# A change to a kernel

A Trainium2 kernel in raw Bass. Each change is traced through the code before it is run; then its result is given, and at the end why.

## The inputs

From the reference program:

~~~python
D_MODEL = 1024
BATCH = 1
SEQ = 256
DEPTH = 2
MIX_WIDTH = D_MODEL
ATTN_WIDTH = MIX_WIDTH // 2
POOL_WIDTH = MIX_WIDTH - ATTN_WIDTH
HEAD_DIM = 64
N_HEADS = ATTN_WIDTH // HEAD_DIM
N_KV_HEADS = 2
GROUP = N_HEADS // N_KV_HEADS
KV_WIDTH = N_KV_HEADS * HEAD_DIM
WINDOW = 128
BLOCK = 128
ROT_DIM = HEAD_DIM // 4
ROPE_THETA = 500000.0
POOL_WINDOWS = (2, 4, 8, 16)
N_POOL_GROUPS = len(POOL_WINDOWS)
POOL_GROUP_WIDTH = POOL_WIDTH // N_POOL_GROUPS
IN_WIDTH = ATTN_WIDTH + 2 * KV_WIDTH + POOL_WIDTH
D_FF = ((int(np.ceil(8 * D_MODEL / 3)) + 255) // 256) * 256
N_MOD = 6
EPS = 1e-6
NEG_INF = -1e30
MLA_HEADS = 4
MLA_NOPE = 128
MLA_ROPE = 64
MLA_V = 128
MLA_Q_RANK = 384
MLA_KV_RANK = 256
MLA_ROPE_BASE = 10000.0
Q_BLOCK = 128
GLA_HEADS = 4
GLA_DK = 32
GLA_DV = 64
GLA_GATE_RANK = 16
GLA_GATE_NORM = 16.0
GLA_CHUNK = 64
RET_HEADS = 4
RET_DK = 32
RET_DV = 64
RET_CHUNK = 64
RET_ROPE_BASE = 10000.0
D_IN = sum(IN_SIZES)
D_FF_2 = 2816
CONV_W = 3
def setup_inputs(seed=0):
    out = dict(first_inputs(seed))
    for name, value in second_inputs(seed + 1).items():
        if name != "x":
            out[name + "_2"] = value
    return out
def setup_inputs(seed=0):
    import zlib
    import numpy as np
    out = dict(_drawn_inputs(seed))
    spreads = {}
    factors = {'g_pre_mix': 3.156,
     'g_pre_ffn': 2.994,
     'mla_q_norm_2': 8.0,
     'mla_kv_norm_2': 4.106,
     'mla_out_norm_2': 4.298,
     'gla_b_gate_2': 8.0,
     'gla_out_norm_2': 8.0,
     'ret_out_norm_2': 8.0,
     'ffn_norm_2': 4.291,
     'ffn_conv_b_2': 6.21,
     'final_norm_2': 2.802}
    for name, (base, spread) in spreads.items():
        noise = np.random.default_rng([zlib.crc32(name.encode()), seed]).standard_normal(out[name].shape)
        drawn = base * np.exp(spread * noise) if base else spread * noise
        out[name] = __import__('jax').numpy.asarray(drawn.astype(out[name].dtype))
    for name, factor in factors.items():
        out[name] = (out[name] * factor).astype(out[name].dtype)
    return out
~~~

## The kernel

This version passes the check below. Parts that the changes do not touch are left out, as marked.

~~~python
from contextlib import ExitStack
import numpy as np
import concourse.bass as bass
from concourse import mybir
F32 = mybir.dt.float32
F32R = mybir.dt.float32r
I32 = mybir.dt.int32
ALU = mybir.AluOpType
ACT = mybir.ActivationFunctionType
AX_X = mybir.AxisListType.X
P = 128
S = 256
D = 1024
KT = D // P
# ... lines 15 to 21 left out
HEAD_DIM = 64
ROT = 16
POOLS = (2, 4, 8, 16)
SLOT = 2048
# ... lines 26 to 31 stand in the diff
    def put(name, a):
        a = np.asarray(a, np.float32).reshape(P, -1)
        start = sum(b.shape[1] for b in parts)
        at[name] = (start, start + a.shape[1])
        parts.append(a)
    def rot_matrix(period, half):
        r = np.zeros((P, P))
        for m in range(P):
# ... lines 40 to 42 left out
            elif o < 2 * half:
# ... lines 44 to 100 left out
    (L, kind, w) for L in range(2) for w in range(2) for kind in ("shift", "scale", "gate"))}
# ... lines 102 to 130 left out
    for L in range(NL):
# ... lines 132 to 146 left out
UNITS = unit_list()
UNIT_NO = {u[0]: n for n, u in enumerate(UNITS)}
SPLITS = [u[0] for u in UNITS if u[0][0] != "ada"]
SPLIT_NO = {u: n for n, u in enumerate(SPLITS)}
def tiled(w):
    rows, cols = w.shape
# ... lines 153 to 161 left out
    for (kind, L, i), kt, cols in UNITS:
# ... lines 163 to 176 left out
        elif kind in ("qr", "qn"):
# ... lines 178 to 193 left out
    for name, tiles in VECTORS:
# ... lines 195 to 209 left out
def build(nc, counts, a_x, a_pos, a_const, const_at, a_vec, a_w, a_ink, a_whole, a_bias, a_norm, a_cnorm, a_sinks, a_gatew, a_poolw, a_c, out):
    ctx = ExitStack()
    with ctx:
# ... lines 213 to 222 left out
        def sig(name, *key, frees=None, by=1):
            s = sem(name)
            so_far[name] += by
            counts.value[(name, *key)] = so_far[name]
            if frees is not None:
                counts.freed_by[frees] = (name, *key)
            return s, by
        def due(name, *key):
            return sem(name), counts.value.get((name, *key), 1)
# ... lines 232 to 234 left out
        raw_w = sb("raw_w", [P, NRAW, SLOT])
# ... lines 236 to 246 left out
        final = raw[:, :, :].rearrange("p t s -> p (t s)").rearrange("p (b n) -> p b n", b=2)
# ... lines 248 to 256 left out
        bias, crow = shared[:, 0:1280], shared[:, 0:640]
# ... lines 258 to 261 left out
        c_row = sb("c_row", [P, D])
# ... lines 263 to 267 left out
        poolw = sb("poolw", [P, 2, 4, P])
        ssq = sb("ssq", [P, 2, 2])
# ... lines 270 to 274 left out
        tmp = sb("tmp", [P, 512])
# ... lines 276 to 280 left out
        pos_f = start[:, 514:516]
        ang = start[:, 528:544]
        turns = start[:, 544:576].rearrange("p (i s) -> p i s", i=2)
        turn_no, part = start[:, 576:592], start[:, 592:608]
# ... lines 285 to 291 stand in the diff
                                               ("probT", 6 * 512, F32), ("pooled", 1024, F32))
        qk = qk[:, :].rearrange("p (t s) -> p t s", t=5)
        tok = tok[:, :].rearrange("p (b n) -> p b n", b=2)
        prob = prob[:, :].rearrange("p (b n) -> p b n", b=6)
# ... lines 296 to 299 left out
        _, prob2, probT2 = overlay(("ctok_under", 784, F32), ("prob2", 1024, F32), ("probT2", 1536, F32))
# ... lines 301 to 323 left out
        def raw_view(unit):
            n = UNIT_NO[unit]
            return raw_w[:, n % NRAW, 0:UNITS[n][1] * UNITS[n][2]]
        def halves(unit):
            _, kt, cols = UNITS[UNIT_NO[unit]]
# ... lines 329 to 332 left out
        def cols(c):
            return slice(512 * c, 512 * (c + 1))
# ... lines 335 to 347 left out
        def ps(job):
            return psum[bank_of[job]]
        @block.tensor
        def _(pe):
# ... lines 352 to 354 left out
            def take(job, b=None):
                if b is None:
                    b = rotation[0][turn[0] % len(rotation[0])]
                    turn[0] += 1
                if occupant[b] is not None and occupant[b] in counts.freed_by:
                    pe.wait_ge(*due(*counts.freed_by[occupant[b]]))
                occupant[b] = job
                bank_of[job] = b
                return psum[b]
            stream = [0]
            def weights(unit, job):
# ... lines 366 to 370 left out
                _, kt, n = UNITS[UNIT_NO[unit]]
# ... lines 372 to 384 left out
            def product(job, unit, src, wait=None, c0=0, n=2, bank=None, between=None):
# ... lines 386 to 388 left out
                order = [(i, t) for i in range(n) for t in range(kts)] if wait is None else [(i, t) for t in range(kts) for i in range(n)]
                for i, t in order:
                    if wait is not None and i == 0:
                        wait(t)
                    if between is not None and (i, t) == (1, 0):
                        between()
                    c = c0 + P * i
                    kw = {} if wait is None or n == 1 else {"skip_group_check": True}
                    done = exact(two(b, i), [v_[:, t, c:c + P] for v_ in w], [v_[:, t, :] for v_ in src],
                                 start=(t == 0 and (i == 0 or wait is None)), stop=(t == kts - 1), **kw)
                return done.then_inc(*sig(*job))
            def tokens(o, unit, job, T, src=both, c0=0, n=256, wait=None, between=None):
                w = weights(unit, job)
                kts = UNITS[UNIT_NO[unit]][1]
                for t in range(kts):
                    if between is not None and t == kts // 2:
                        between()
                    if wait is not None:
                        wait(t)
                    done = exact(o, [half(v_[:, t, :], T) for v_ in src], [v_[:, t, c0:c0 + n] for v_ in w],
                                 start=(t == 0), stop=(t == kts - 1))
                return done
            def transposes(job, srcs):
                b = take(job)
                for i, s_ in enumerate(srcs):
# ... lines 414 to 422 stand in the diff
                return (lambda t: pe.wait_ge(*due("hid_lo", L, t))), (lambda t: t % RING), (hid_hi, hid_lo)
            def into_y(L, w, unit, T, first=False, last=False, before_last=None):
                wait, slot, src = (mixed_wait, down_wait)[w](L)
                wt = weights(unit, ("y", L, w, T, 1) if last else ("used", unit))
                for c in range(2):
                    job = ("y", L, w, T, c)
                    if first:
                        take(job, 4 * w + 2 * T + c)
                    for n in range(2):
                        t = 2 * unit[2] + n
                        if (c, n) == (1, 1) and before_last is not None:
                            before_last()
                        wait(t)
                        done = exact(ps(job)[:, :], [half(v_[:, slot(t), :], T) for v_ in src], [v_[:, n, cols(c)] for v_ in wt],
# ... lines 437 to 441 left out
            def whole_into_y(u, T, before_last=None):
                pe.wait_ge(*due(f"whole_in{u}"))
                pe.wait_ge(*(due("attn_cat", 0, u) if u < 2 else due("pool_cat", 0, u - 2)))
                for c in range(2):
                    job = ("y", 0, 0, T, c)
# ... lines 447 to 453 stand in the diff
                    if u == 1:
                        done.then_inc(*sig(*job))
                if T == 1 and u != 1:
                    done.then_inc(*sig("used_whole", u))
            def ending(L, w, one, other, front):
                N = after(L, w)
                if (L, w) == (0, 0):
# ... lines 461 to 466 left out
                    whole_into_y(1, 1, before_last=lambda: turn_norm(N, 0))
# ... lines 468 to 473 left out
                if N[0] == "final":
# ... lines 475 to 505 left out
            def attention_windowed(L):
# ... lines 507 to 530 left out
                if L == 0:
                    places = [(T, c) for c in range(3) for T in range(2)]
                    at = {0: (0, 512), 1: (512, 256), 2: (768, 512)}
# ... lines 534 to 577 left out
                def pool_products():
                    for i in range(2):
                        pe.wait_ge(*due("tok", L, 1, 2))
                        job = ("pool", L, i)
                        b = take(job)
                        for g in range(2):
                            gi = 2 * i + g
                            o = two(b, g)
                            nc.tensor.matmul(o, tok[:, 0, 768 + P * gi:768 + P * (gi + 1)], k("band", 384 * gi, 384 * gi + 256), start=True, stop=False)
                            last = nc.tensor.matmul(o[:, P:2 * P], tok[:, 1, 768 + P * gi:768 + P * (gi + 1)], k("band", 384 * gi + 256, 384 * gi + 384),
# ... lines 588 to 594 stand in the diff
                        b = take(job)
                        for g in range(2):
                            last = group(two(b, g), [(poolw[:, L, 2 * i + g, :], pooled[:, 2 * i + g, :])])
                        last.then_inc(*sig(*job))
                pe.wait_ge(*due("const_mid", 0))
                if L == 0:
# ... lines 601 to 604 left out
                    for n, (T, u) in enumerate(((0, 2), (0, 3), (1, 2), (1, 3)), 1):
# ... lines 606 to 643 left out
            def attention_mixed(L):
# ... lines 645 to 675 left out
                for T in range(2):
                    take(("vm", L, T))
                    tokens(ps(("vm", L, T))[:, :], ("ukv", L, 0), ("vm", L, T), T, src=ckv, c0=512, n=512).then_inc(*sig("vm", L, T))
# ... lines 679 to 758 left out
            def feed_forward(L):
                def turn_back(T):
                    pe.wait_ge(*due("gtok", L, T))
                    for f in range(2):
                        b = take(("gu", L, f)) if T == 0 else ps(("gu", L, f))
                        for h in range(2):
                            done = nc.tensor.transpose(b[:, 256 * h + P * T:256 * h + P * (T + 1)], gtok[:, T, 256 * f + P * h:256 * f + P * (h + 1)],
# ... lines 766 to 771 left out
                for kind, _, i in ffn_units(L)[2:-2]:
# ... lines 773 to 779 left out
                if L + 1 == NL:
                    following = None
                elif L + 1 < 2:
                    following = front("in0", ("mix", L + 1), L + 1, [("in", L + 1, 0), ("in", L + 1, 1)])
# ... lines 784 to 789 stand in the diff
            for T in range(2):
                turn_norm(("mix", 0), T)
            for L in range(NL):
                if L < 2:
                    attention_windowed(L)
                else:
                    attention_mixed(L)
                last = [("wo", L, i) for i in ((0, 1) if L < 2 else (3, 2))]
                ending(L, 0, *last, front("gt", ("ffn", L), L, [("gu", L, 0), ("gu", L, 1)]))
# ... lines 799 to 810 stand in the diff
                if unit == ("gu", 1, 8):
                    sp.wait_ge(*due("smax", 1, 5))
                    sp.wait_ge(*due("poolw", 1, 1))
                    sp.dma_start(const[:, const_mid:], a_const[:, const_late:]).then_inc(*sig("const_late", 0, by=16))
# ... lines 815 to 822 stand in the diff
                    sp.dma_start(whole[u].rearrange("p t c -> p (t c)"), a_whole[u, :, :]).then_inc(*sig(f"whole_in{u}", by=16))
                for kk in INK_AFTER.get(unit, ()):
                    sp.dma_start(ink[kk], a_ink[kk, :, :]).then_inc(*sig(f"ink_in{kk}", by=16))
            for T in range(2):
                for c in range(2):
                    sp.wait_ge(*due("normed", ("final", 0), T, c))
                    sp.dma_start(out[:, T, cols(c)], final[:, T, cols(c)]).then_inc(*sig("stored", T, c, by=16))
            sp.wait_ge(*due("stored", 1, 1))
        @block.gpsimd
        def _(pool):
            steps = [0]
            def step(ins):
                steps[0] += 1
                ins.then_inc(*sig("pool_step", steps[0]))
                pool.wait_ge(*due("pool_step", steps[0]))
# ... lines 838 to 854 left out
            def load(dst, src, n, name, *key):
                pool.dma_start(dst, src.to_broadcast([P, n])).then_inc(*sig(name, *key, by=16))
            def row_out(L, kind, w):
                n = ROWS[(L, kind, w)]
                pool.wait_ge(*due("modcol", L, kind, w))
                pool.dma_start(mod_rows[n, :].rearrange("(t p) -> p t", p=P), modcol[:, n, :], allow_slow_non_contiguous=True).then_inc(
                    *sig("row_out", n, by=16))
            def row_back(L, kind, w):
# ... lines 863 to 865 left out
                load(rows[:, slot, :], mod_rows[n:n + 1, :], D, f"row{slot}", L, kind, w)
# ... lines 867 to 869 left out
            def plain_row(N):
                row, (_, n) = norm_row(N)
                load(row, a_norm[n:n + 1, :], D, "row2" if N[0] == "ffn" else "row1", "norm", N)
            def sinks_in(L):
                pool.wait_ge(*due("sinks_in", 0))
                pool.wait_ge(*due("tr", ("mix", L), 1, 1))
                for n in range(6):
                    nh, w1, at = (2, 257, 4 * (n // 2) + 2 * (n % 2)) if n < 4 else (4, 129, 4 * (n - 4))
                    pr = prob[:, n, 0:nh * w1].rearrange("p (h k) -> p h k", h=nh)
                    last = nc.gpsimd.tensor_scalar(pr[:, :, w1 - 1], sinks[:, L, at:at + nh], -1.0, None, ALU.mult)
# ... lines 880 to 896 stand in the diff
            plain_row(("mix", 2))
            plain_row(("ffn", 2))
            pool.wait_ge(*due("tok", 1, 1, 2))
            load(crow, a_cnorm[0:1, :], 640, "crow_in", 2)
            pool.wait_ge(*due("normed", ("mix", 2), 1, 1))
            plain_row(("mix", 3))
            pool.wait_ge(*due("normed", ("ffn", 2), 1, 1))
            pool.wait_ge(*due("cat_raw", 2, 5))
            load(crow, a_cnorm[1:2, :], 640, "crow_in", 3)
            plain_row(("ffn", 3))
            pool.wait_ge(*due("normed", ("mix", 3), 1, 1))
            plain_row(("final", 0))
        @block.scalar
# ... lines 910 to 920 stand in the diff
                if m < 2:
                    sc.wait_ge(*due("in", 0, 1, 2))
                elif m < NSPLIT:
                    sc.wait_ge(*due("used_whole", 2))
                if m >= NSPLIT:
                    sc.wait_ge(*due(*counts.last_use.get(SPLITS[m - NSPLIT], ("none",))))
                for i in parts:
                    cut = halves(unit)[i]
                    nc.scalar.activation(hi_w[:, m % NSPLIT, cut], raw_view(unit)[:, cut], ACT.Identity).then_inc(*sig("hi_w", unit, i))
            def squares(key, T, c, wait, src):
                sc.wait_ge(*wait)
                nc.scalar.activation(junk[:, :], src, ACT.Square, accum_out=ssq[:, T, c:c + 1]).then_inc(*sig("squared", *key, T, c))
                if c == 0:
                    sc.wait_ge(*due("squared", *key, T, 0))
                    nc.scalar.activation(sbias[:, T, :], ssq[:, T, 0:1], ACT.Identity, bias=k("eps"), scale=1.0 / D).then_inc(*sig("sbias", *key, T))
            def root(name, key, T, i):
                sc.wait_ge(*due("sbias", *key, T))
                sc.wait_ge(*due("squared", *key, T, 1))
                r = tok_rstd[:, T, i:i + 1]
                nc.scalar.activation(r, ssq[:, T, 1:2], ACT.Ln, bias=sbias[:, T, :], scale=1.0 / D).then_inc(*sig("mean_log", *key, T))
# ... lines 941 to 957 left out
                    copy(("tr", N, T, c), in_hi[:, 4 * c:4 * c + 4, P * T:P * (T + 1)], by_tile(ps(("tr", N, T, c))), "in_hi", N, T, c, frees=False)
# ... lines 959 to 981 left out
            def row_in(L, kind, w):
                slot = ("gate", "scale", "shift").index(kind)
                for c in range(2):
                    copy(("spread", L, kind, w, c), rows[:, slot, cols(c)], ps(("spread", L, kind, w, c))[:, :], "row", L, kind, w, c)
            def by_tile(bank):
                return bank[:, :].rearrange("p (t s) -> p t s", s=P)
            def copy(job, dst, src, name, *key, frees=True, **kw):
                sc.wait_ge(*due(*job))
                return nc.scalar.activation(dst, src, ACT.Identity, **kw).then_inc(*sig(name, *key, frees=job if frees else None))
            def round_cat(L, tiles):
                for t in tiles:
# ... lines 993 to 999 stand in the diff
                r = tok_rstd[:, :, 1]
                nc.scalar.activation(r, ssq[:, :, 0], ACT.Ln, bias=k("eps"), scale=1.0 / D).then_inc(*sig("mean_log", N, 1))
                sc.wait_ge(*due("mean_log", N, 1))
                nc.scalar.activation(r, r, ACT.Exp, scale=-0.5).then_inc(*sig("rstd", N, 1))
                for T in range(2):
                    for c in range(2):
                        copy(("tr", N, T, c), raw[:, 4 * c:4 * c + 4, P * T:P * (T + 1)], by_tile(ps(("tr", N, T, c))), "turned", T, c)
                sc.preload_act_table_set("silu_and_others")
# ... lines 1008 to 1010 left out
                sc.preload_act_table_set("natural_log_exp_and_others")
            def attention_windowed(L):
                def qk_in(T, c):
                    dst = qk[:, 0:4, P * T:P * (T + 1)] if c == 0 else qk[:, 4, P * T:P * (T + 1)]
                    src = by_tile(ps(("qkT", L, T, c))) if c == 0 else ps(("qkT", L, T, c))[:, 0:P]
                    copy(("qkT", L, T, c), dst, src, "qk_in", L, T, c)
                def probT_in(n):
                    copy(("probT", L, n), probT[:, n, :], ps(("probT", L, n))[:, :], "probT_in", L, n)
                def exps(n):
                    nh, w = (2, 257) if n < 4 else (4, 129)
                    sc.wait_ge(*due("smax", L, n))
                    for i in range(nh):
                        last = nc.scalar.activation(prob[:, n, w * i:w * i + w], prob[:, n, w * i:w * i + w], ACT.Exp,
                                                    bias=smax[:, n, i:i + 1], scale=-1.0, accum_out=ssum[:, n, i:i + 1])
# ... lines 1025 to 1032 left out
                def pooled_in():
                    for i in range(2):
                        copy(("pool", L, i), pooled[:, 2 * i:2 * i + 2, :].rearrange("p t s -> p (t s)"), ps(("pool", L, i))[:, :], "pooled", L, i)
                def pool_whole():
                    for i in range(2):
                        sc.wait_ge(*due("poolw", 0, i))
                        for g in range(2):
                            t = 4 + 2 * i + g
                            last = nc.scalar.activation(raw[:, t, :], ps(("poolw", 0, i))[:, 256 * g:256 * (g + 1)], ACT.Identity,
                                                        scale=v("pool_scale0", 2 * i + g))
                        last.then_inc(*sig("pool_cat", 0, i, frees=("poolw", 0, i)))
                def pool_hi(i):
                    sc.wait_ge(*due("poolw", L, i))
                    for g in range(2):
                        t = 4 + 2 * i + g
                        last = nc.scalar.activation(in_hi[:, t, :], ps(("poolw", L, i))[:, 256 * g:256 * (g + 1)], ACT.Identity,
                                                    scale=v(f"pool_scale{L}", 2 * i + g))
                    last.then_inc(*sig("pool_hi", L, i))
                if L == 0:
                    qk_in(0, 0)
                    qk_in(1, 0)
# ... lines 1054 to 1062 stand in the diff
                    exps(3)
                    shares(2)
                    probT_in(0)
# ... lines 1066 to 1113 left out
            def attention_mixed(L):
# ... lines 1115 to 1120 left out
                def c_root(T):
                    sc.wait_ge(*due("csq", "z01", L, T))
                    nc.scalar.activation(cbias[:, T, :], cssq[:, T, 1:2], ACT.Identity, bias=k("eps"), scale=1.0 / 256)
                    nc.scalar.activation(c_rstd[:, T, 0:1], cssq[:, T, 0:1], ACT.Ln, bias=k("eps"), scale=1.0 / 384).then_inc(*sig("c_log", L, T, 0))
# ... lines 1125 to 1127 left out
                    nc.scalar.activation(c_rstd[:, T, 1:2], cssq[:, T, 2:3], ACT.Ln, bias=cbias[:, T, :], scale=1.0 / 256).then_inc(*sig("c_log", L, T, 1))
# ... lines 1129 to 1145 left out
                nc.scalar.activation(gk, ps(("gqk", L))[:, 256:512], ACT.Identity).then_inc(*sig("gqk_raw", L, frees=("gqk", L)))
# ... lines 1147 to 1159 left out
                def exp(n):
                    nh, w = (2, 256) if n < 2 else (4, 128)
                    sc.wait_ge(*due("smax", L, n))
                    for i in range(nh):
                        last = nc.scalar.activation(prob2[:, n % 2, w * i:w * (i + 1)], prob2[:, n % 2, w * i:w * (i + 1)], ACT.Exp,
                                                    bias=smax[:, n % 2, i:i + 1], scale=-1.0, accum_out=ssum[:, n % 2, i:i + 1])
# ... lines 1166 to 1180 left out
                nc.scalar.activation(expk, expk, ACT.Ln, bias=1.0).then_inc(*sig("lsig", L, 2))
# ... lines 1182 to 1199 left out
                for m, n in enumerate(order):
                    sc.wait_ge(*due("o_in", L, n))
                    nc.scalar.activation(head_sq[:, m, :], raw[:, 2 * n:2 * n + 2, :], ACT.Square).then_inc(*sig("hsq", L, n))
                prepare(("wo", L, 1))
                for m, n in enumerate(order):
# ... lines 1205 to 1208 left out
                    nc.scalar.activation(rstd[:, m % 2, :], ps(job)[:, :], ACT.Ln, bias=k("eps"), scale=1.0 / (64 if n >= 2 else 128)).then_inc(
# ... lines 1210 to 1216 left out
                for i in range(2):
                    sc.wait_ge(*due("gate", L, i))
                    nc.scalar.activation(gates[:, 2 * i:2 * i + 2, :].rearrange("p t s -> p (t s)"), ps(("gate", L, i))[:, :], ACT.Silu).then_inc(
# ... lines 1220 to 1225 left out
            def feed_forward(L):
# ... lines 1227 to 1230 left out
                def silu_of(f):
# ... lines 1232 to 1234 left out
                    src = ps(("gu", L, f))[:, 0:256] if L < 2 else conv[:, f % 2, :]
                    nc.scalar.activation(silu[:, f % 2, :], src, ACT.Silu).then_inc(*sig("silu", L, f))
# ... lines 1237 to 1248 left out
                for p in range(2, len(ffn_units(L)) - 2):
                    kind, _, f = units[p]
# ... lines 1251 to 1291 left out
        def _(ve):
            steps = [0]
            def step(ins):
                steps[0] += 1
                ins.then_inc(*sig("ve_step", steps[0]))
                ve.wait_ge(*due("ve_step", steps[0]))
            taken = [0]
            def in_turn(unit):
                assert UNITS[taken[0]][0] == unit, (unit, UNITS[taken[0]][0])
                taken[0] += 1
            def lo(unit, parts=(0, 1)):
# ... lines 1303 to 1307 left out
                elif m < NSPLIT:
                    ve.wait_ge(*due("used_whole", 3))
                for i in parts:
                    cut = halves(unit)[i]
                    ve.wait_ge(*due("hi_w", unit, i))
                    nc.vector.tensor_tensor(lo_w[:, m % NSPLIT, cut], raw_view(unit)[:, cut], hi_w[:, m % NSPLIT, cut].bitcast(F32),
                                            ALU.subtract).then_inc(*sig("lo_w", unit, i))
            def ada_tile(l, n, f):
# ... lines 1316 to 1321 stand in the diff
                return ins.then_inc(*sig(*(("ada", unit) if f == 1 else ("ada_first", unit))))
            def ada(l, n):
                unit = ("ada", l, n)
# ... lines 1325 to 1331 left out
            def mod_column(l, kind, w, at, a, b, dst):
                m, c = mods[:, l, at + a:at + b], v(f"ada_b{l}", at + a, b - a)
                g = v(f"g_{'post' if kind == 'gate' else 'pre'}_{'mix' if w == 0 else 'ffn'}{l}", a, b - a)
                add = nc.vector.tensor_tensor(dst, m, c, ALU.add)
                if kind == "shift":
                    return add
                step(add)
                if kind == "gate":
                    return nc.vector.tensor_tensor(dst, dst, g, ALU.mult)
                return nc.vector.scalar_tensor_tensor(dst, dst, 1.0, g, ALU.add, ALU.mult)
# ... lines 1342 to 1344 left out
            def gain(L, w, T, c):
                if L >= 2:
                    return
                if w == 0:
                    ve.wait_ge(*due("row", L, "gate", 0, c))
# ... lines 1350 to 1352 left out
                ve.wait_ge(*due("squared", L, w, T, c))
                if T == 1:
                    ve.wait_ge(*due("x", L, w, 0, c))
                nc.vector.tensor_tensor(gained[:, cols(c)], ps(job)[:, :], rows[:, 0, cols(c)], ALU.mult).then_inc(*sig("gained", *job))
            def residual(L, w, T):
                if L < 2:
                    ve.wait_ge(*due("rstd_post", L, w, T))
                for c in range(2):
                    job = ("y", L, w, T, c)
                    here = x[:, T, cols(c)]
                    if L >= 2:
                        ve.wait_ge(*due(*job))
                        nc.vector.tensor_tensor(here, here, ps(job)[:, :], ALU.add).then_inc(*sig("x", *job[1:], frees=job))
                    else:
                        ve.wait_ge(*due("gained", *job))
                        nc.vector.scalar_tensor_tensor(here, gained[:, cols(c)], tok_rstd[:, T, 0:1], here, ALU.mult, ALU.add).then_inc(
                            *sig("x", *job[1:], frees=job))
            def scale(N, T):
                for c in range(2):
                    if T == 0:
                        ve.wait_ge(*(due("row1", N[1], "scale", 0) if N[0] == "mix" else due("row", N[1], "scale", 1, c)))
                    else:
                        ve.wait_ge(*due("normed", N, 0, c))
                    ve.wait_ge(*due("x", *before(N), T, c))
                    nc.vector.tensor_tensor(scaled[:, cols(c)], x[:, T, cols(c)], rows[:, 1, cols(c)], ALU.mult).then_inc(*sig("scaled", N, T, c))
            def norm(N, T):
                ve.wait_ge(*due("rstd", N, 1 if N == ("mix", 0) else T))
# ... lines 1380 to 1388 stand in the diff
                        if N[0] == "ffn":
                            ve.wait_ge(*due("row", N[1], "shift", 1, c))
                        else:
                            ve.wait_ge(*due("row2", N[1], "shift", 0))
                        ins = nc.vector.scalar_tensor_tensor(dst, scaled[:, cols(c)], r, rows[:, 2, cols(c)], ALU.mult, ALU.add)
                    else:
                        row, _ = norm_row(N)
                        ve.wait_ge(*due("row2" if N[0] == "ffn" else "row1", "norm", N))
                        ins = nc.vector.scalar_tensor_tensor(dst, x[:, T, cols(c)], r, row[:, cols(c)], ALU.mult, ALU.mult)
                    ins.then_inc(*sig("normed", N, T, c))
            def by_tile(ap):
                return ap.rearrange("p (t s) -> p t s", s=P)
            def boundary(L, w, units):
                N = after(L, w)
                def rest(T, c):
# ... lines 1404 to 1407 left out
                    nc.vector.tensor_tensor(in_lo[:, 4 * c:4 * c + 4, s_], by_tile(ps(("tr", N, T, c))[:, :]), in_hi[:, 4 * c:4 * c + 4, s_].bitcast(F32),
                                            ALU.subtract).then_inc(*sig("in_lo", N, T, c, frees=("tr", N, T, c)))
# ... lines 1410 to 1441 left out
            def softmax(L, n, nh, w, w1, scale, mask, buf, bufs):
# ... lines 1443 to 1447 left out
                nc.vector.scalar_tensor_tensor(pr[:, :, 0:w], ps(job)[:, 0:nh * w].rearrange("p (h k) -> p h k", h=nh), -scale,
                                               bcast(mask, nh), ALU.mult, ALU.add).then_inc(*sig("scored", L, n, frees=job))
                ve.wait_ge(*due("scored", L, n))
                nc.vector.tensor_reduce(smax[:, n % bufs, 0:nh], pr, AX_X, ALU.min).then_inc(*sig("smax", L, n))
            def normalize(L, n, nh, w, w1, buf, bufs):
                ve.wait_ge(*due("exp", L, n))
                step(nc.vector.reciprocal(ssum[:, n % bufs, 0:nh], ssum[:, n % bufs, 0:nh]))
                pr = buf[:, n % bufs, 0:nh * w1].rearrange("p (h k) -> p h k", h=nh)
                nc.vector.tensor_tensor(pr[:, :, 0:w], pr[:, :, 0:w], ssum[:, n % bufs, 0:nh].rearrange("p (h o) -> p h o", o=1).to_broadcast([P, nh, w]),
                                        ALU.mult).then_inc(*sig("prob", L, n))
            def rotate(q, rot, cos, sin, n, name, *key, frees):
                w = 256 * n
                r3 = q.rearrange("p (t s) -> p t s", t=n)
                step(nc.vector.tensor_tensor(tmp[:, 0:w].rearrange("p (t s) -> p t s", t=n), rot.rearrange("p (t s) -> p t s", t=n),
                                             bcast(sin, n), ALU.mult))
                step(nc.vector.tensor_tensor(r3, r3, bcast(cos, n), ALU.mult))
# ... lines 1464 to 1470 stand in the diff
                    norm(N, T)
                ve.wait_ge(*due("vec"))
                nc.vector.tensor_copy(vcol[:, :], ps(("vec",))[:, 0:NVEC * P]).then_inc(*sig("vcol", 0, frees=("vec",)))
                scale, shift = (modcol[:, ROWS[(0, kind, 0)], :] for kind in ("scale", "shift"))
                for tiles in ((0,), (1,), (2, 3), (4, 5), (6, 7)):
                    j, a, b = tiles[0] // 2, tiles[0], tiles[-1] + 1
                    if tiles == (0,):
                        ada_tile(0, 0, 0)
                        ve.wait_ge(*due("ada_first", ("ada", 0, 0)))
                    elif tiles == (1,):
# ... lines 1481 to 1489 left out
                    step(mod_column(0, "scale", 0, 8, a, b, scale[:, a:b]))
# ... lines 1491 to 1497 left out
            def evacuate(L, T, c):
# ... lines 1499 to 1501 left out
                ins = nc.vector.tensor_tensor(t, ps(job)[:, 0:n], bias[:, a:a + n], ALU.add)
                if c == 2:
                    ins.then_inc(*sig("tok", L, T, 2, frees=job))
                    return
                ins.then_inc(*sig("tok", L, T, c, frees=job))
                ve.wait_ge(*due("tok", L, T, c))
# ... lines 1508 to 1516 left out
            def attention_windowed(L):
# ... lines 1518 to 1528 left out
                def pool_lo(i):
                    ve.wait_ge(*due("pool_hi", L, i))
                    for g in range(2):
                        t = 4 + 2 * i + g
                        nc.vector.scalar_tensor_tensor(in_lo[:, t, :], ps(("poolw", L, i))[:, 256 * g:256 * (g + 1)], v(f"pool_scale{L}", 2 * i + g),
                                                       in_hi[:, t, :].bitcast(F32), ALU.mult, ALU.subtract).then_inc(
                            *sig("cat_lo", L, t, frees=("poolw", L, i)))
                def attn_lo():
                    for jp in range(2):
                        ve.wait_ge(*due("attn_hi", L, jp))
                        for j in range(2):
                            t = 2 * jp + j
                            nc.vector.tensor_tensor(in_lo[:, t, :], ps(("attn", L, jp))[:, 256 * j:256 * (j + 1)], in_hi[:, t, :].bitcast(F32),
                                                    ALU.subtract).then_inc(*sig("cat_lo", L, t, frees=("attn", L, jp)))
# ... lines 1543 to 1549 stand in the diff
                    ada(0, 9)
                    evacuate(0, 0, 2)
                    evacuate(0, 1, 2)
                    ve.wait_ge(*due("const_mid", 0))
# ... lines 1554 to 1574 left out
                else:
                    ve.wait_ge(*due("bias_in", 1))
# ... lines 1577 to 1608 left out
            def attention_mixed(L):
# ... lines 1610 to 1624 left out
                def turned(T):
# ... lines 1626 to 1634 left out
                    last.then_inc(*sig("kr2", L, T, frees=("cT", L, T, 1)))
# ... lines 1636 to 1662 left out
                nc.vector.tensor_scalar(lsum, ps(("ggate", L))[:, 0:256], v(f"gla_b{l}"), None, ALU.add).then_inc(*sig("ggate_in", L, frees=("ggate", L)))
# ... lines 1664 to 1671 left out
                for hd in range(4):
                    ve.wait_ge(*due("rscore", L, hd))
                    nc.vector.tensor_tensor(attT[:, hd, 0:256], ps(("rscore", L, hd))[:, 0:256], k("decay", 256 * hd, 256 * hd + 256), ALU.mult)
                    nc.vector.tensor_tensor(attT[:, hd, 256:384], ps(("rscore", L, hd))[:, 256:384], k("decay", 256 * hd, 256 * hd + 128),
                                            ALU.mult).then_inc(*sig("ratt", L, hd, frees=("rscore", L, hd)))
# ... lines 1677 to 1692 left out
                for hd in range(4):
                    ve.wait_ge(*due("gscore", L, hd))
                    nc.vector.tensor_tensor(attT[:, hd, 0:256], ps(("gscore", L, hd))[:, 0:256], k("glamask"), ALU.mult)
                    nc.vector.tensor_tensor(attT[:, hd, 256:384], ps(("gscore", L, hd))[:, 256:384], k("glamask", 0, P),
                                            ALU.mult).then_inc(*sig("gatt", L, hd, frees=("gscore", L, hd)))
# ... lines 1698 to 1721 left out
            def feed_forward(L):
# ... lines 1723 to 1743 left out
                for p in range(2, len(ffn_units(L)) - 2):
                    kind, _, f = units[p]
# ... lines 1746 to 1805 left out
    for _ in range(2):
# ... lines 1807 to 1814 left out
~~~

## The check

Each version is built for the chip and then run in the instruction-level simulator with its race detector on. The run must end, and the outputs must be finite and agree with the reference within bounds. A version can fail by a data race, a semaphore race, a deadlock, NaN or inf, wrong values, a read of memory that it has not written, or a refusal by the build. The simulator fills memory that was never written with NaN and refuses most reads of bytes that still belong to an earlier tile.

## Change 1, to the kernel above

~~~diff
--- before.py
+++ after.py
@@ -26,6 +26,7 @@
 NRAW = 4
 NSPLIT = 4
 RING = 6
+BIAS = ((0, 512), (512, 512), (1024, 256))
 PAIRED = [h for j in range(4) for h in (j, j + 4)]
 def const_table():
     parts, at = [], {}
@@ -285,7 +286,7 @@
         _, gained, scaled, normed, gtok, hid_hi, hid_lo = overlay(
             ("early", 2816, F32), ("gained", D, F32), ("scaled", D, F32), ("normed", D, F32), ("gtok", 1024, F32),
             ("hid_hi", RING * S, F32R), ("hid_lo", RING * S, F32R))
-        junk = gtok[:, 0:512]
+        junk, early_junk = gtok[:, 0:512], gtok[:, 0:1024]
         gtok = gtok[:, :].rearrange("p (b n) -> p b n", b=2)
         hid_hi, hid_lo = (t[:, :].rearrange("p (t s) -> p t s", t=RING) for t in (hid_hi, hid_lo))
         qk, tok, prob, probT, pooled = overlay(("qk", 1280, F32), ("tok", 2560, F32), ("prob", 6 * 516, F32),
@@ -414,9 +415,10 @@
                     last = nc.tensor.transpose(b[:, P * i:P * (i + 1)], s_, k("ident"))
                 last.then_inc(*sig(*job))
             def turn_norm(N, T):
+                src = gained if N == ("mix", 0) and T == 1 else normed
                 for c in range(2):
                     pe.wait_ge(*due("normed", N, T, c))
-                    transposes(("tr", N, T, c), [normed[:, 512 * c + P * i:512 * c + P * (i + 1)] for i in range(4)])
+                    transposes(("tr", N, T, c), [src[:, 512 * c + P * i:512 * c + P * (i + 1)] for i in range(4)])
             def mixed_wait(L):
                 return (lambda t: pe.wait_ge(*due("cat_lo", L, t))), (lambda t: t), both
             def down_wait(L):
@@ -447,7 +449,7 @@
                     if u == 2:
                         take(job, 2 * T + c)
                     for n in range(2):
-                        if (c, n) == (1, 1) and before_last is not None:
+                        if (c, n) == (0, 1) and before_last is not None:
                             before_last()
                         done = nc.tensor.matmul(ps(job)[:, :], half(raw[:, 2 * u + n, :], T), whole[u][:, n, cols(c)],
                                                 start=(u == 2 and n == 0), stop=(u == 1 and n == 1))
@@ -588,7 +590,7 @@
                                                     start=False, stop=True)
                         last.then_inc(*sig(*job))
                 def pool_weights():
-                    pe.wait_ge(*due("poolw_in", 0))
+                    pe.wait_ge(*due("poolw_in", L))
                     for i in range(2):
                         job = ("poolw", L, i)
                         pe.wait_ge(*due("pooled", L, i))
@@ -784,6 +786,15 @@
                 else:
                     following = front("z01", ("mix", L + 1), L + 1, [("z", L + 1, 0), ("z", L + 1, 1)])
                 ending(L, 1, ("wd", L, WD - 2), ("wd", L, WD - 1), following)
+            def spread_first(job, row, n):
+                o = take(job)
+                nc.tensor.matmul(o[:, 0:n], tmp[0:1, 0:P], row, start=True, stop=True).then_inc(*sig(*job))
+            pe.wait_ge(*due("ve_step", 1))
+            pe.wait_ge(*due("c_in", 1))
+            for c in range(2):
+                spread_first(("first_spread", c), c_row[0:1, cols(c)], 512)
+            for c, (a, n) in enumerate(BIAS):
+                spread_first(("first_spread", 2 + c), bias[0:1, a:a + n], n)
             pe.wait_ge(*due("const_in", 0))
             pe.wait_ge(*due("vec_in", 0))
             transposes(("vec",), [vrow[:, P * g:P * (g + 1)] for g in range(NVEC)])
@@ -799,12 +810,17 @@
                 feed_forward(L)
         @block.sync
         def _(sp):
+            sp.dma_start(c_row[0:1, :], a_c).then_inc(*sig("c_in", 0, by=16))
+            sp.dma_start(bias[0:1, :], a_bias[0:1, :]).then_inc(*sig("c_in", 1, by=16))
             sp.dma_start(x[:, :, :], a_x).then_inc(*sig("x_in", 0, by=16))
             sp.dma_start(const[:, 0:const_mid], a_const[:, 0:const_mid]).then_inc(*sig("const_in", 0, by=16))
-            sp.dma_start(c_row[:, :], a_c.to_broadcast([P, D])).then_inc(*sig("c_in", 0, by=16))
+            at = [sum(kt * n_cols for _, kt, n_cols in UNITS[:n]) * P for n in range(3)]
+            for n in range(2):
+                tiles = a_w[at[n]:at[n + 1]].rearrange("(p f w) -> p f w", p=P, f=2)
+                sp.dma_start(raw_w[:, n, 0:D], tiles[:, 0, :]).then_inc(*sig(f"ada_half{n}", 0, by=16))
             off = 0
             for n, (unit, kt, n_cols) in enumerate(UNITS):
-                if n == 1:
+                if n == 0:
                     sp.dma_start(vrow[:, :], a_vec).then_inc(*sig("vec_in", 0, by=16))
                 if unit == ("ada", 0, 9):
                     sp.dma_start(const[:, const_mid:const_late], a_const[:, const_mid:const_late]).then_inc(*sig("const_mid", 0, by=16))
@@ -815,8 +831,12 @@
                 if n >= NRAW:
                     old = UNITS[n - NRAW][0]
                     sp.wait_ge(*due(*(("ada", old) if old[0] == "ada" else ("lo_w", old, 1))))
-                sp.dma_start(raw_view(unit), a_w[off:off + P * kt * n_cols].rearrange("(p w) -> p w", p=P)).then_inc(
-                    *sig(f"raw_w{n % NRAW}", unit, by=16))
+                if n < 2:
+                    tiles = a_w[at[n]:at[n + 1]].rearrange("(p f w) -> p f w", p=P, f=2)
+                    sp.dma_start(raw_w[:, n, D:2 * D], tiles[:, 1, :]).then_inc(*sig(f"raw_w{n}", unit, by=16))
+                else:
+                    sp.dma_start(raw_view(unit), a_w[off:off + P * kt * n_cols].rearrange("(p w) -> p w", p=P)).then_inc(
+                        *sig(f"raw_w{n % NRAW}", unit, by=16))
                 off += P * kt * n_cols
                 if unit in WHOLE_AFTER:
                     u = WHOLE_AFTER[unit]
@@ -880,17 +900,16 @@
                 last.then_inc(*sig("sinks_set", L))
             angles()
             pool.wait_ge(*due("ada", ("ada", 0, 7)))
-            load(bias, a_bias[0:1, :], 1280, "bias_in", 0)
             pool.dma_start(sinks[:, :, :], a_sinks.rearrange("(o l) n -> o l n", o=1).to_broadcast([P, 2, HEADS])).then_inc(*sig("sinks_in", 0, by=16))
-            pool.dma_start(poolw[:, :, :, :], a_poolw.rearrange("l g c d -> c l g d")).then_inc(*sig("poolw_in", 0, by=16))
+            pool.dma_start(poolw[:, 0, :, :], a_poolw[0].rearrange("g c d -> c g d")).then_inc(*sig("poolw_in", 0, by=16))
             pool.dma_start(gatew[:, :, :], a_gatew.rearrange("l g n -> g l n")).then_inc(*sig("gatew_in", 0, by=16))
             sinks_in(0)
-            pool.wait_ge(*due("tok", 0, 1, 2))
-            load(bias, a_bias[1:2, :], 1280, "bias_in", 1)
             pool.wait_ge(*due("normed", ("ffn", 0), 1, 1))
             mod_row(0, "gate", 1)
             mod_row(1, "shift", 0)
             mod_row(1, "scale", 0)
+            load(bias, a_bias[1:2, :], 1280, "bias_in", 1)
+            pool.dma_start(poolw[:, 1, :, :], a_poolw[1].rearrange("g c d -> c g d")).then_inc(*sig("poolw_in", 1, by=16))
             sinks_in(1)
             pool.wait_ge(*due("normed", ("ffn", 1), 1, 1))
             mod_row(1, "gate", 1)
@@ -910,11 +929,14 @@
         def _(sc):
             sc.dma_start(pos_i[:, :], a_pos).then_inc(*sig("pos_in", 0, by=16))
             sc.preload_act_table_set("silu_and_others")
+            for c in range(2):
+                if c == 0:
+                    sc.wait_ge(*due("first_spread", 1))
+                nc.scalar.activation(c_row[:, cols(c)], ps(("first_spread", c))[:, :], ACT.Silu).then_inc(*sig("c_act", c, frees=("first_spread", c)))
+            sc.preload_act_table_set("natural_log_exp_and_others")
             sc.wait_ge(*due("x_in", 0))
-            for T, dst in enumerate((scaled, gained)):
-                nc.scalar.activation(dst[:, :], x[:, T, :], ACT.Square, accum_out=ssq[:, T, 0:1]).then_inc(*sig("squared", ("mix", 0), T, 0))
-            sc.wait_ge(*due("c_in", 0))
-            nc.scalar.activation(c_row[:, :], c_row[:, :], ACT.Silu).then_inc(*sig("c_act", 0))
+            for T, dst in enumerate((scaled[:, :], early_junk)):
+                nc.scalar.activation(dst, x[:, T, :], ACT.Square, accum_out=ssq[:, T, 0:1]).then_inc(*sig("squared", ("mix", 0), T, 0))
             def prepare(unit, parts=(0, 1)):
                 m = SPLIT_NO[unit]
                 sc.wait_ge(*due(f"raw_w{UNIT_NO[unit] % NRAW}", unit))
@@ -993,7 +1015,6 @@
                     sc.wait_ge(*due("cat_raw", L, t))
                     nc.scalar.activation(in_hi[:, t, :], raw[:, t, :], ACT.Identity).then_inc(*sig("cat_hi", L, t))
             def started():
-                sc.preload_act_table_set("natural_log_exp_and_others")
                 N = ("mix", 0)
                 sc.wait_ge(*due("const_in", 0))
                 sc.wait_ge(*due("squared", N, 1, 0))
@@ -1054,9 +1075,9 @@
                     qk_in(0, 1)
                     qk_in(1, 1)
                     exps(0)
-                    pooled_in()
                     exps(1)
                     shares(0)
+                    pooled_in()
                     exps(2)
                     shares(1)
                     pool_whole()
@@ -1316,6 +1337,9 @@
                 unit = ("ada", l, n)
                 if f == 0:
                     in_turn(unit)
+                if f == 0 and UNIT_NO[unit] < 2:
+                    ve.wait_ge(*due(f"ada_half{UNIT_NO[unit]}"))
+                elif f == 0 or UNIT_NO[unit] < 2:
                     ve.wait_ge(*due(f"raw_w{UNIT_NO[unit] % NRAW}", unit))
                 w = raw_view(unit).rearrange("p (f k) -> p f k", f=2)[:, f, :]
                 ins = nc.vector.scalar_tensor_tensor(w, w, 1.0, c_row[:, :], ALU.mult, ALU.mult, accum_out=mods[:, l, 2 * n + f:2 * n + f + 1])
@@ -1380,9 +1404,10 @@
                 r = tok_rstd[:, T, 1:2]
                 for c in range(2):
                     dst = final[:, T, cols(c)] if N[0] == "final" else normed[:, cols(c)]
-                    if T == 1 and N[0] != "final":
+                    if T == 1 and N[0] != "final" and N != ("mix", 0):
                         ve.wait_ge(*due("tr", N, 0, c))
                     if N == ("mix", 0):
+                        dst = (normed, gained)[T][:, cols(c)]
                         ins = nc.vector.tensor_scalar(dst, x[:, T, cols(c)], r, None, ALU.mult)
                     elif modulated(N):
                         ve.wait_ge(*due("scaled", N, T, c))
@@ -1464,7 +1489,11 @@
                 nc.vector.tensor_tensor(q, q, tmp[:, 0:w], ALU.add).then_inc(*sig(name, *key, frees=frees))
                 ve.wait_ge(*due(name, *key))
             def started():
-                ve.wait_ge(*due("c_act", 0))
+                step(nc.vector.memset(tmp[0:1, 0:P], 1.0))
+                ve.wait_ge(*due("first_spread", 4))
+                for c, (a, n) in enumerate(BIAS):
+                    nc.vector.tensor_copy(bias[:, a:a + n], ps(("first_spread", 2 + c))[:, 0:n]).then_inc(*sig("bias_set", c, frees=("first_spread", 2 + c)))
+                ve.wait_ge(*due("c_act", 1))
                 ada_tile(0, 4, 0)
                 N = ("mix", 0)
                 for T in range(2):
@@ -1543,7 +1572,7 @@
                 if L == 0:
                     ada(0, 8)
                     ve.wait_ge(*due("rope1", 0))
-                    ve.wait_ge(*due("bias_in", 0))
+                    ve.wait_ge(*due("bias_set", 2))
                     for c in range(2):
                         for T in range(2):
                             evacuate(0, T, c)
~~~

### Trace

1. Hunks in diff order.
 - `BIAS` covers 512+512+256 = 1280 columns, the width of `bias`.
 - `early_junk = gtok[:, 0:1024]`.
 - `turn_norm` reads `gained` for ("mix",0), T=1.
 - `whole_into_y` calls `before_last` at (0,1) instead of (1,1).
 - `pool_weights` waits on ("poolw_in", L).
 - PE gains five `spread_first` matmuls, each taking a rotation bank.
 - SP loads one row each of `c_row` and `bias`, and units 0 and 1 in halves. `vrow` moves to n=0.
 - Pool drops the layer 0 bias load, splits the `poolw` load, and moves bias 1 later.
 - ACT applies Silu from PSUM, preloads the log table earlier, squares into `scaled` and `early_junk`, and runs `pooled_in` after `shares(0)`.
 - VE waits by halves, normalizes T=1 into `gained`, does a memset of `tmp`, and copies the bias.

2. Is the broadcast fed with written bytes? VE runs `step(nc.vector.memset(tmp[0:1, 0:P], 1.0))`; PE waits `due("ve_step", 1)`, value 1. SP's two row loads add 16 each to `c_in`, and PE waits `due("c_in", 1)` = 32, the full count of both DMAs, so sharing the semaphore is harmless. Operands are K=1, M=128, N=512 or 256, in SBUF at partition 0, fp32 into one bank each. 1.0 times the row gives the row on all 128 partitions. Whether `started()` is the first VE caller of `step` lies in omitted lines; a different first step would leave `tmp` unwritten. The function's name and its opening place in the work point to it being first.

3. Can ACT overwrite `c_row` while PE still reads it? ACT waits `due("first_spread", 1)`, value 2, before either write. Matmuls complete in program order, as the Trainium skill's TensorE page says, so spreads 0 and 1 have both read their row. VE waits `due("c_act", 1)` = 2 before `ada_tile` reads all 1024 columns.

4. Does the bias copy have the same protection? VE waits `due("first_spread", 4)` = 5, so all three bias matmuls have finished reading `bias[0:1]`, and `tmp` is free for `rotate` too. `evacuate` waits `due("bias_set", 2)` = 3. What else lies in `shared` at the start, and where `start` lies, is in omitted lines. If they overlapped, the time-zero row load would meet `angles()`. The printed `start` columns (514 to 608) follow a 512-column block and do not show that overlap.

5. Banks: five more jobs enter the rotation. Spread jobs 0 and 1 are freed by `c_act`, jobs 2 to 4 by `bias_set`. Supposing four rotation banks, spreads take 0,1,2,3,0, `vec` takes 1, and the four `tr` jobs take 2,3,0,1. Spread 4 waits `c_act` 0, which needs only spread 1. The last `tr` waits `vcol`, which VE reaches after both norms; `norm` T=1 no longer waits on `tr`. With eight banks the last two `tr` jobs need only `c_act`. No cycle in either case. `take` waits on each occupant's release; the full later order is not printed.

6. Does `gained` now collide? The old T=1 square wrote it; that write now goes to `early_junk`. VE writes `gained[:, cols(c)]`, signals `normed`, and PE transposes the same 512 columns. If overlays are laid in sequence, `gained` is 2816..3840 of the area and `tok[:, 1]` is 2560..3840. `evacuate(0, 1, c)` follows a PE product that comes after the transposes, so it is ordered. `early_junk` would be 5888..6912, inside `prob` (3840..6936). Pool's sink writes wait `due("tr", ("mix", L), 1, 1)`, which follows `normed`, `rstd` and the wait on `squared` T=1. That chain closes it.

7. Weight halves: each of units 0 and 1 has P*2048 elements. `at` gives 0, 262144 and 524288, and f=2, w=1024 matches VE's "(f k)" view. VE's f=0 waits `ada_half0` or `ada_half1` = 16; f=1 waits `raw_w0` or `raw_w1` = 16. Unit 4's slot reuse waits `("ada", old)`, signalled at f=1, after the f=0 tile on VE. For n=2 the branch `f == 0 or UNIT_NO[unit] < 2` waits once as before. `off` still advances for all units.

8. `poolw`: layer 0 fills `poolw[:, 0]`, count 16; layer 1 is issued after `normed ("ffn", 0)`, count 32. PE's wait for 16 is long past by then, so increments cannot mix. The source `a_poolw[0]` as "c g d" has shape [128, 4, 128], matching the destination. Bias 1 is issued after the same `normed` wait, hence after VE's layer 0 evacuations. `bias_in` 1 is now 16, with no earlier increment. The preceding `mod_row` calls feed the ("mix",1) norm, which VE needs before it evacuates layer 1 anyway.

9. Can `before_last` at (0,1) deadlock? `whole_into_y(1, 1, before_last=lambda: turn_norm(N, 0))` now waits `normed ("ffn",0), 0, c` before ("y",0,0,1,0) is signalled; formerly that signal came first. The T=0 chain is `squared`, `gained`, `rstd_post`, `x`, `scaled`, `normed`. None of its printed waits names a T=1 job: `gain` waits on T=0's `x` only for T=1, and `norm` T=0 needs `rstd` T=0. A cycle requires ACT or VE to place a T=1 square or gain ahead of the T=0 norm; the boundary order is omitted. The open sum stays in its own y bank, since `take` gives the transposes another bank unless the rotation includes it.

10. `pooled_in` moves after `exps(1)` and `shares(0)`, and `pool_whole` still follows it. The pool banks are held longer. A cycle would need PE to take one of them, or to wait for `pooled`, before `smax` 1 or the input of `shares(0)`; that PE order is omitted. The consumer, PE `pool_weights`, waits `due("pooled", L, i)`, so values are safe.

11. Tables: Silu now runs before the `natural_log_exp_and_others` preload, and Ln and Exp follow it. Square and Identity are the only other functions in the printed start. The Trainium skill's ScalarE page says cheap functions are filler in every set, and that the back end puts a load before an activation that needs one.

12. Weighing: the new data paths close by printed waits. The riskiest new access is the overwrite of `c_row` by ACT, closed by `sc.wait_ge(*due("first_spread", 1))`. The open risk is a deadlock through the earlier `before_last` or the later `pooled_in`, with a smaller one of aliasing in `shared`. No printed line makes either certain, so the forecast is a pass.

Verdict before the run: it passes the check (chance of passing: 66 in 100).

### Result

The version failed with a semaphore race.

~~~text
SemaphoreRace: DVE (I-12022) waits for semaphore $205 ada_half0 >= 1, which can be met part-way through SP (I-9126) (incremented it to 16): on hardware the wait may pass before all of it has landed.
~~~

## Trying a fix

The message says that DVE's wait on `ada_half0` asks for 1, while SP's DMA raises that semaphore to 16. SP records its load with `sig(f"ada_half{n}", 0, by=16)`, so `counts.value` holds 16 under ("ada_half0", 0). The change's new line in `ada_tile` calls `due(f"ada_half{UNIT_NO[unit]}")` without the 0. It looks up ("ada_half0",), finds nothing, and `counts.value.get` falls back to 1. Step 7 took the value as 16. A DMA's semaphore can pass 1 before its data have landed, so the wait must name the recorded key. Mending the wait covers units 0 and 1 together and follows the keyed SP loads beside it. The change's other printed waits match their signals' keys.

~~~diff
--- before.py
+++ after.py
@@ -1339,5 +1339,5 @@
                     in_turn(unit)
                 if f == 0 and UNIT_NO[unit] < 2:
-                    ve.wait_ge(*due(f"ada_half{UNIT_NO[unit]}"))
+                    ve.wait_ge(*due(f"ada_half{UNIT_NO[unit]}", 0))
                 elif f == 0 or UNIT_NO[unit] < 2:
                     ve.wait_ge(*due(f"raw_w{UNIT_NO[unit] % NRAW}", unit))
~~~

With the key, `due` returns 16 for `ada_half0` and `ada_half1`, so each first half has landed before VE multiplies it. SP issues these loads without waiting on VE, so the larger count adds no cycle, and no space is used. The stop came early in the run, so a later fault may still be hidden: the earlier `before_last`, the later `pooled_in`, or aliasing in `shared`. Their printed waits look sound, which favours a pass. Chance of passing: 70 in 100.

The patched version passed the check.

The pass confirms that the missing key was the fault and that no second one stops the check; nothing was run on a chip. The patch cures it and gives up nothing: VE still starts on a first half without waiting for the second. Dropping the `0` from SP's `sig` would have served as well. The run tested the change's hunks together, so it proves none of them alone.

## Why change 1 failed

The rule that decides is the one in the Trainium skill's DMA page: only the full 16 means that all the data has landed, and a lower value does not tell which bytes have. Before the change, VE's wait for the first tile of each of these units was `due(f"raw_w{UNIT_NO[unit] % NRAW}", unit)`, whose key matched the signal of the whole load.

A chip could be harmed too: the load spans 128 partitions and so runs on 16 engines, each posting its own +1. After the first, `scalar_tensor_tensor` could read bytes not yet loaded and sum them into `mods`.

The trace in hindsight. Step 7 went wrong: it took the DMA's increment for the wait's value and did not evaluate the call.

Printed neighbours show the two matching styles: `due("x_in", 0)` with `sig("x_in", 0, by=16)`, and `due(f"whole_in{u}")` with `sig(f"whole_in{u}", by=16)`. The new pair mixes them.

Step 12's claim that the new data paths close by printed waits falls with step 7. The deadlocks that steps 9 and 10 left open did not occur: the patched version keeps both reorderings and passes.

To carry over. When a change adds a signal or a wait through name-and-key helpers, evaluate both calls to the exact dictionary key and resulting number, above all where a missed lookup falls back to a default. For a wait on a DMA's own semaphore that guards its data, the number must include that DMA's full increment, 16 here. Where other DMAs that share its semaphore can be in flight with it, the number must include theirs too.
